# A change to a kernel

A Trainium2 kernel in Tile. Each change is traced through the code before it is run; then its result is given, and at the end why.

## The inputs

From the reference program:

~~~python
D_MODEL = 1024
BATCH = 1
SEQ = 1024
DEPTH = 2
A_HEADS = 4
A_KEY_DIM = 128
A_VAL_DIM = 128
A_KEY_WIDTH = A_HEADS * A_KEY_DIM
A_WIDTH = A_HEADS * A_VAL_DIM
HGRN_CHUNK = 64
B_WIDTH = D_MODEL - A_WIDTH
B_BLOCKS = 8
B_BLOCK_DIM = B_WIDTH // B_BLOCKS
B_CONV = 4
RG_C = 8.0
C_HEADS = 16
C_HEAD_DIM = D_MODEL // C_HEADS
Q_BLOCK = 128
D_FF = 2816
FFN_CONV = 3
EPS = 1e-6
N_EVEN = (DEPTH + 1) // 2
N_ODD = DEPTH // 2
EVEN_SIZES = (A_KEY_WIDTH, A_KEY_WIDTH, A_WIDTH, A_WIDTH, B_WIDTH, B_WIDTH)
EVEN_IN = sum(EVEN_SIZES)
ODD_SIZES = (D_MODEL, D_MODEL, D_MODEL, C_HEADS)
ODD_IN = sum(ODD_SIZES)
kernel_name = 'hybrid_hgrn2_rglru_fox_convffn'
_drawn_inputs = setup_inputs
def setup_inputs(seed: int = 0) -> dict:
    key = jax.random.key(seed)
    ks = jax.random.split(key, 20)
    f32 = jnp.float32
    nrm = jax.random.normal
    a0 = jax.random.uniform(ks[11], (N_EVEN, B_WIDTH), f32, 0.9 ** (1.0 / RG_C), 0.999 ** (1.0 / RG_C))
    return {
        'x': nrm(ks[0], (BATCH, SEQ, D_MODEL), f32),
        'norm_gains': 1.0 + 0.1 * nrm(ks[1], (DEPTH, 4, D_MODEL), f32),
        'even_w_in': nrm(ks[2], (N_EVEN, D_MODEL, EVEN_IN), f32) * D_MODEL ** -0.5,
        'hgrn_lb_logits': 0.1 * nrm(ks[3], (DEPTH + 1, A_KEY_WIDTH), f32),
        'hgrn_norm': 1.0 + 0.1 * nrm(ks[4], (N_EVEN, A_WIDTH), f32),
        'rg_conv_w': nrm(ks[5], (N_EVEN, B_CONV, B_WIDTH), f32) * B_CONV ** -0.5,
        'rg_conv_b': 0.01 * nrm(ks[6], (N_EVEN, B_WIDTH), f32),
        'rg_wa': nrm(ks[7], (N_EVEN, B_BLOCKS, B_BLOCK_DIM, B_BLOCK_DIM), f32) * B_BLOCK_DIM ** -0.5,
        'rg_ba': 0.01 * nrm(ks[8], (N_EVEN, B_WIDTH), f32),
        'rg_wx': nrm(ks[9], (N_EVEN, B_BLOCKS, B_BLOCK_DIM, B_BLOCK_DIM), f32) * B_BLOCK_DIM ** -0.5,
        'rg_bx': 0.01 * nrm(ks[10], (N_EVEN, B_WIDTH), f32),
        'rg_lambda': jnp.log(a0) - jnp.log1p(-a0),
        'even_w_out': nrm(ks[12], (N_EVEN, A_WIDTH + B_WIDTH, D_MODEL), f32) * (A_WIDTH + B_WIDTH) ** -0.5,
        'odd_w_in': nrm(ks[13], (N_ODD, D_MODEL, ODD_IN), f32) * D_MODEL ** -0.5,
        'fox_f_bias': jax.random.uniform(ks[14], (N_ODD, C_HEADS), f32, 1.0, 5.0),
        'odd_w_out': nrm(ks[15], (N_ODD, D_MODEL, D_MODEL), f32) * D_MODEL ** -0.5,
        'ffn_w_up': nrm(ks[16], (DEPTH, D_MODEL, 2 * D_FF), f32) * D_MODEL ** -0.5,
        'ffn_conv_w': nrm(ks[17], (DEPTH, FFN_CONV, 2 * D_FF), f32) * FFN_CONV ** -0.5,
        'ffn_conv_b': 0.01 * nrm(ks[18], (DEPTH, 2 * D_FF), f32),
        'ffn_w_down': nrm(ks[19], (DEPTH, D_FF, D_MODEL), f32) * D_FF ** -0.5,
    }
def setup_inputs(seed=0):
    import zlib
    import numpy as np
    out = dict(_drawn_inputs(seed))
    spreads = {}
    factors = {'hgrn_lb_logits': 8.0, 'rg_ba': 34.946, 'rg_bx': 25.755, 'ffn_conv_b': 4.76}
    for name, (base, spread) in spreads.items():
        noise = np.random.default_rng([zlib.crc32(name.encode()), seed]).standard_normal(out[name].shape)
        drawn = base * np.exp(spread * noise) if base else spread * noise
        out[name] = __import__('jax').numpy.asarray(drawn.astype(out[name].dtype))
    for name, factor in factors.items():
        out[name] = (out[name] * factor).astype(out[name].dtype)
    return out
~~~

## The kernel

This version passes the check below. Parts that the changes do not touch are left out, as marked.

~~~python
from contextlib import ExitStack
import concourse.bass as bass
import concourse.tile as tile
from concourse import mybir
from concourse.masks import make_identity
from concourse._compat import with_exitstack
F32 = mybir.dt.float32
F32R = mybir.dt.float32r
I32 = mybir.dt.int32
BF16 = mybir.dt.bfloat16
U8 = mybir.dt.uint8
AF = mybir.ActivationFunctionType
ALU = mybir.AluOpType
AX = mybir.AxisListType
PSUM = bass.MemoryType.PSUM
DRAM = bass.MemoryType.DRAM
P = 128
D = 1024
T = 1024
KT = D // P
HT = 512
NH = T // HT
DFF = 2816
FT = DFF // P
EPS = 1e-6
NEG = -3.0e38
NSLOT = 23
NHALF = 11
KEY_STEPS, SCORE_STEPS, GATE_STEPS, MIX_STEPS, OUT_STEPS = 26, 8, 14, 20, 20
NORM_STEPS, DOWN_NORM_STEPS, TURN_STEPS = ((36, 46), (36, 30)), (36, 56), 2
AHEAD = 6
HF = FT // 2
PASSES = ((0, 1), (2, 3)), ((0, 1), (2,), (3,))
# ... lines 34 to 54 left out
):
    nc = tc.nc
    act, dve, pe, pool = nc.scalar, nc.vector, nc.tensor, nc.gpsimd
    const = ctx.enter_context(tc.tile_pool(name="const", bufs=1))
    dram = ctx.enter_context(tc.tile_pool(name="dram", bufs=1, space=DRAM))
    small = ctx.enter_context(tc.tile_pool(name="small", bufs=3))
    psp = ctx.enter_context(tc.tile_pool(name="psp", bufs=2, space=PSUM))
    rawp = ctx.enter_context(tc.tile_pool(name="rawp", bufs=3))
    wp = ctx.enter_context(tc.tile_pool(name="wp", bufs=4))
    hpool = ctx.enter_context(tc.tile_pool(name="hpool", bufs=4))
    low = [False]
    pools = {}
    stage = [None]
    def open_stage(**bufs):
        if stage[0] is not None:
            stage[0].close()
        stage[0] = ExitStack()
        pools.clear()
        for name, n in bufs.items():
            pools[name] = stage[0].enter_context(tc.tile_pool(name=name, bufs=n, reuse_waits="tile"))
    def open_rows():
        open_stage(s4=NSLOT, s2=NHALF)
    open_rows()
    def slot(name, shape=(P, D), dt=F32):
        return pools["s4"].tile(list(shape), dt, tag="s4", name=name)
    def half_slot(name, shape=(P, HT), dt=F32):
        return pools["s2"].tile(list(shape), dt, tag="s2", name=name)
    def bank(name):
        return psp.tile([P, HT], F32, tag="b4", name=name, bufs=4)
    def pj():
        return psp.tile([P, HT], F32, tag="pj", name="pj")
    def tr():
        return psp.tile([P, 4, P], F32, tag="tr", name="tr")
    x_rows = [x[0, t * P : (t + 1) * P, :] for t in range(8)]
    out_rows = [out[0, t * P : (t + 1) * P, :] for t in range(8)]
    mids = [
        [dram.tile([P, D], F32, tag=f"mid{i}_{t}", name=f"mid{i}_{t}") for t in range(8)]
        for i in range(3)
    ]
    hidden = [
        {
            nm: [dram.tile([P, n, HT] if n > 1 else [P, HT], F32, tag=f"{nm}_{l}_{f}", name=f"{nm}_{l}_{f}") for f in range(HF)]
# ... lines 97 to 100 left out
    started = [dram.tile([P, 2, HT], F32, tag=f"started{f}", name=f"started{f}") for f in range(AHEAD)]
    ident = const.tile([P, P], F32, name="ident")
    make_identity(nc, ident)
    later = []
    def after(n, fn):
        later.append([n, fn])
    def run_later(force=False):
        for it in later:
            it[0] -= 1
        while later:
            due = [it for it in later if force or it[0] <= 0]
            if not due:
                break
            for it in due:
                later.remove(it)
                it[1]()
    def rsqrt(v, n, tagp):
        y = small.tile([P, n], F32, tag=f"ry{n}", name=f"ry_{tagp}")
        c = small.tile([P, n], F32, tag=f"rc{n}", name=f"rc_{tagp}")
        dve.tensor_scalar(
            out=y.bitcast(I32), in0=v.bitcast(I32), scalar1=-0.5, scalar2=float(0x5F3759DF),
            op0=ALU.mult, op1=ALU.add,
        )
        for _ in range(3):
            dve.tensor_tensor(out=c, in0=y, in1=y, op=ALU.mult)
            dve.scalar_tensor_tensor(out=c, in0=c, scalar=-0.5, in1=v, op0=ALU.mult, op1=ALU.mult)
            dve.scalar_tensor_tensor(out=y, in0=c, scalar=1.5, in1=y, op0=ALU.add, op1=ALU.mult)
        return y
    def log1p_into(o, e, tmp, tmp2):
        dve.tensor_scalar(out=tmp, in0=e, scalar1=2.0, scalar2=None, op0=ALU.add)
        dve.reciprocal(out=tmp, in_=tmp)
        dve.tensor_tensor(out=tmp, in0=tmp, in1=e, op=ALU.mult)
        dve.tensor_tensor(out=tmp2, in0=tmp, in1=tmp, op=ALU.mult)
        dve.tensor_scalar(out=o, in0=tmp2, scalar1=1.0 / 15.0, scalar2=None, op0=ALU.mult)
        for n in (13, 11, 9, 7, 5, 3):
            dve.scalar_tensor_tensor(out=o, in0=o, scalar=1.0 / n, in1=tmp2, op0=ALU.add, op1=ALU.mult)
        dve.scalar_tensor_tensor(out=o, in0=o, scalar=1.0, in1=tmp, op0=ALU.add, op1=ALU.mult)
    def load_split(src, a, alloc=None):
        b = HT // a
        raw = rawp.tile([P, a, b], F32, tag="raw", name="raw")
        nc.sync.dma_start(out=raw, in_=src)
        if alloc is None:
            hl = wp.tile([P, 2, a, b], F32R, tag="hl", name="hl")
        else:
            hl = alloc([P, 2, a, b])
        act.copy(hl[:, 0], raw)
        (pool if low[0] else dve).tensor_tensor(out=hl[:, 1], in0=raw, in1=hl[:, 0].bitcast(F32), op=ALU.subtract)
        return hl
    def split(hi, lo, src):
        act.copy(hi, src)
        dve.tensor_tensor(out=lo, in0=src, in1=hi.bitcast(F32), op=ALU.subtract)
    def mm3(o, wh, wl, xh, xl, start, stop, taps=False):
        pe.matmul(o, wh, xh, start=start, stop=False, skip_group_check=taps)
        pe.matmul(o, wh, xl, start=False, stop=False, skip_group_check=taps)
        pe.matmul(o, wl, xh, start=False, stop=stop, skip_group_check=taps)
    def load_cols(w, alloc=None):
        return [load_split(w[i].rearrange("p (k c) -> p k c", k=4), 4, alloc) for i in range(2)]
    def proj_steps(o, wt, h, half):
        hh, hl = h[half]
        for k in range(KT):
            w = wt[k // 4]
            mm3(o, w[:, 0, k % 4], w[:, 1, k % 4], hh[:, k, :], hl[:, k, :], k == 0, k == KT - 1)
            yield
    def proj_cols(o, wt, h, half):
        for _ in proj_steps(o, wt, h, half):
            run_later()
    def new_half(i):
        return tuple(hpool.tile([P, KT, HT], F32R, tag="hT", name=f"h{s}{i}") for s in "hl")
    def new_h():
        return [new_half(i) for i in range(NH)]
    def rows_cols():
        return [hpool.tile([P, KT, HT], F32, tag="hT", name=f"hb{i}") for i in range(NH)]
    def gain_bcast(l, i):
        gs = []
        for n in range(2):
            g = half_slot(f"gain{l}{i}")
            nc.gpsimd.dma_start(out=g, in_=gains[l, i, n * HT : (n + 1) * HT].partition_broadcast(P))
            gs.append(g)
        return gs
    def root(a, b):
        nv, y, c = (small.tile([P, 1], F32, tag=f"r{t}", name=f"r{t}") for t in "vyc")
        dve.tensor_scalar(out=a, in0=a, scalar1=D * EPS, scalar2=None, op0=ALU.add)
        dve.tensor_scalar(out=nv, in0=b, scalar1=a, scalar2=-0.5 / D, op0=ALU.add, op1=ALU.mult)
        dve.tensor_scalar(
            out=y.bitcast(I32), in0=nv.bitcast(I32), scalar1=-0.5, scalar2=float(0x5F3759DF - 2**30 - 2**22),
            op0=ALU.mult, op1=ALU.add,
        )
        for _ in range(3):
            dve.tensor_scalar(out=c, in0=y, scalar1=y, scalar2=nv, op0=ALU.mult, op1=ALU.mult)
            dve.scalar_tensor_tensor(out=y, in0=c, scalar=1.5, in1=y, op0=ALU.add, op1=ALU.mult)
        return y
    def moments(n, parts):
        if n == 1:
            return root(*parts)
        ss = small.tile([P, n], F32, tag=f"m{n}", name="ss")
        srcs = parts if isinstance(parts, list) else [parts]
        if len(srcs) == 2:
            dve.tensor_tensor(out=ss, in0=srcs[0], in1=srcs[1], op=ALU.add)
            dve.tensor_scalar(out=ss, in0=ss, scalar1=1.0 / D, scalar2=EPS, op0=ALU.mult, op1=ALU.add)
        else:
            dve.tensor_scalar(out=ss, in0=srcs[0], scalar1=1.0 / D, scalar2=EPS, op0=ALU.mult, op1=ALU.add)
        return rsqrt(ss, n, "m")
    def norm_rows(xts, g, spare=None):
        n = len(xts)
        ss = small.tile([P, n], F32, tag=f"ss{n}", name="ss")
        hts = []
        for i in range(n):
            ht = spare[i] if spare else slot("ht")
            act.activation(out=ht, in_=xts[i], func=AF.Square, accum_out=ss[:, i : i + 1])
            hts.append(ht)
        rs = moments(n, ss)
        for i in range(n):
# ... lines 213 to 219 left out
    def turns(ts, hts, h, new=None):
        new = new or tr
        def turn(t, ht, q):
            c0 = (t % 4) * P
            tp = new()
            for k in range(4):
                pe.transpose(tp[:, k, :], ht[:, (4 * q + k) * P : (4 * q + k + 1) * P], ident)
            if not isinstance(h[t // 4], tuple):
                act.copy(h[t // 4][:, 4 * q : 4 * q + 4, c0 : c0 + P], tp)
                return
            hh, hl = h[t // 4]
            split(hh[:, 4 * q : 4 * q + 4, c0 : c0 + P], hl[:, 4 * q : 4 * q + 4, c0 : c0 + P], tp)
        return [lambda t=t, ht=ht, q=q: turn(t, ht, q) for t, ht in zip(ts, hts) for q in range(2)]
    def turn_later(ts, hts, h, n, new=None, gap=TURN_STEPS):
        for i, fn in enumerate(turns(ts, hts, h, new)):
            after(n + gap * i, fn)
    def pre_norm(ts, xts, g, h):
        hts = norm_rows(xts, g)
        turn_later(ts, hts, h, NORM_STEPS[ts[0] // 4][ts[0] // 2 % 2], gap=1 if ts[0] == 6 else TURN_STEPS)
    def tok_proj(half, tiles, wsrc, xsrc, gpost, dst, tail, early, passes=((0, 1, 2, 3),), beside=None, part=None, kept={}, primed=None):
        nk = len(tiles)
        ss0 = small.tile([P, 4], F32, tag="ss0", name="ss0")
        ss1 = small.tile([P, 4], F32, tag="ss1", name="ss1")
        def product(nh, acc, ks):
            for k in ks:
                w = kept[k] if nh and k in kept else load_split(wsrc(k, nh), 1)
                if beside and nh == 0:
                    beside(k)
                at = tiles[k]
                for tt, o in acc.items():
                    ah = at[:, 0, tt * P : (tt + 1) * P]
                    al = at[:, 1, tt * P : (tt + 1) * P]
                    mm3(o, ah, al, w[:, 0, 0], w[:, 1, 0], k == ks[0], k == ks[-1])
                    run_later()
        acc = {tt: bank("dn") for tt in range(4)}
        product(0, acc, range(nk))
        y0, y1 = {}, {}
        for tt in range(4):
# ... lines 258 to 260 left out
        def squares(tts):
            for tt in tts:
                y1[tt] = slot("y1")
                if part:
                    dve.tensor_tensor(out=y1[tt][:, :HT], in0=acc[tt], in1=part[tt], op=ALU.add)
                    acc[tt] = y1[tt][:, :HT]
                junk = half_slot("junk") if len(tts) == 1 else y1[tt][:, HT:]
                act.activation(out=junk, in_=acc[tt], func=AF.Square, accum_out=ss1[:, tt : tt + 1])
        def gains(tts):
            for tt in tts:
                dve.tensor_tensor(out=y1[tt][:, HT:], in0=acc[tt], in1=gpost[1], op=ALU.mult)
        def load_res(tt):
            xt = slot("xt")
            nc.sync.dma_start(out=xt, in_=xsrc[4 * half + tt])
            return xt
        res, rest = {}, []
        for ps in passes:
            if part:
                acc = dict(enumerate([pj(), pj()] + [tr().rearrange("p a b -> p (a b)") for _ in range(2)]))
                product(1, acc, [nk - 1])
            else:
                acc = {tt: bank("dn") for tt in ps}
                product(1, acc, sorted(range(nk), key=lambda k: (k + 0.5 if k < len(kept) else (k - len(kept) + 0.7) * nk / (nk - len(kept)))))
            if early:
                squares(ps)
                if primed and ps == passes[-1]:
                    primed()
                if primed:
                    res = {tt: load_res(tt) for tt in ps}
                gains(ps)
            for n in range(0, len(ps), 2):
                tts = ps[n : n + 2]
                xts, spare = [], []
                last = len(tts) == 1
                if not early:
                    squares(tts)
                if last:
                    gains(tts)
                cols = slice(tts[0], tts[-1] + 1)
                rs = moments(len(tts), [ss0[:, cols], ss1[:, cols]])
                if not early and not last:
                    gains(tts)
                for i, tt in enumerate(tts):
                    xt = res.pop(tt) if tt in res else load_res(tt)
                    y, r = y1[tt], rs[:, i : i + 1]
# ... lines 306 to 312 left out
                    else:
                        nc.sync.dma_start(out=dst[4 * half + tt], in_=y)
                    xts.append(y)
                    spare.append(xt)
                rest.append(tail([4 * half + tt for tt in tts], xts, spare))
        for fn in rest:
            if fn:
                fn()
    def tail_to(hn, g):
        return lambda ts, xts, _: pre_norm(ts, xts, g, hn)
    def combined(raws, begun):
        a11, a12, a21, a22 = raws
        def split_of(src, eng):
            w = wp.tile([P, 2, 4, P], F32R, tag="hl", name="hl")
            act.copy(w[:, 0], src)
            eng.tensor_tensor(out=w[:, 1], in0=src, in1=w[:, 0].bitcast(F32), op=ALU.subtract)
            return w
        def mixed(eng, a, b, op):
            t = pools["ws"].tile([P, 4, P], F32, tag="ws", name="ws")
            eng.tensor_tensor(out=t, in0=a, in1=b, op=op)
            return t
        s1 = mixed(pool, a21, a22, ALU.add)
        if begun:
            s2 = mixed(dve, s1, a11, ALU.subtract)
            yield split_of(s2, dve)
            yield split_of(s1, dve)
            yield split_of(mixed(pool, a11, a21, ALU.subtract), dve)
            yield split_of(mixed(dve, a12, s2, ALU.subtract), dve)
            yield split_of(a22, dve)
            return
        yield split_of(a11, pool)
        yield split_of(s1, dve)
        s2 = mixed(dve, s1, a11, ALU.subtract)
        yield split_of(s2, dve)
        yield split_of(mixed(dve, a12, s2, ALU.subtract), dve)
        yield split_of(mixed(pool, a11, a21, ALU.subtract), dve)
        yield split_of(a12, pool)
        yield split_of(a22, dve)
    def up(l, hb, load_first, begin_down):
        cw = cws[l]
        def operand(own):
            shape = [P, 2, 4, HT]
            if own:
                return pools["ops"].tile(shape, F32R, tag="ops", name="op")
            return hpool.tile(shape, F32R, tag="hT", name="op")
        def split_k(b, k, src, eng=dve):
            act.copy(b[:, 0, k : k + 2], src)
            eng.tensor_tensor(out=b[:, 1, k : k + 2], in0=src, in1=b[:, 0, k : k + 2].bitcast(F32), op=ALU.subtract)
        def raw(f, s, i):
            own = s == 0 and "uraw" in pools
            name = "uraw" if own else "raw"
            t = (pools["uraw"] if own else rawp).tile([P, 4, P], F32, tag=name, name=name)
            nc.sync.dma_start(out=t, in_=w_up[l, s * FT + f, i].rearrange("p (k c) -> p k c", k=4))
            return t
        def tap(name="tap"):
            return pools["tap"].tile([P, HT], F32, tag="tap", name=name)
        def room(name):
            tag = "cc" if name == "c" else "cy"
            return pools[tag].tile([P, T], F32, tag=tag, name=name)
        def product(o, a, b, start):
            for k in range(4):
                mm3(o, a[:, 0, k], a[:, 1, k], b[:, 0, k], b[:, 1, k], start and k == 0, k == 3, True)
                run_later()
        def conv(s, f, c):
            ch = s * FT + f
            y = room("y")
            act.activation(out=y, in_=c, func=AF.Identity, scale=cw[:, 2, ch : ch + 1], bias=cw[:, 3, ch : ch + 1])
            for d in (1, 2):
                dve.scalar_tensor_tensor(
                    out=y[:, d:], in0=c[:, : T - d], scalar=cw[:, 2 - d, ch : ch + 1], in1=y[:, d:],
                    op0=ALU.mult, op1=ALU.add,
                )
            return y
        b11, b21 = operand(False), operand(False)
        for i, b in enumerate((b11, b21)):
            for k in (0, 2):
                split_k(b, k, hb[0][:, 4 * i + k : 4 * i + k + 2])
        first = [slice(0, HT), slice(HT, T)]
        order = [f + i * HF for f in range(HF) for i in range(2)]
        for n in range(0, AHEAD, 2):
            ws = [[], []]
            for i in range(2):
                for e, f in enumerate(order[n : n + 2]):
                    a = raw(f, 0, i)
                    w = wp.tile([P, 2, 4, P], F32R, tag="hl", name="hl")
                    act.copy(w[:, 0], a)
                    dve.tensor_tensor(out=w[:, 1], in0=a, in1=w[:, 0].bitcast(F32), op=ALU.subtract)
                    ws[e].append(w)
            xs = []
            for e in range(2):
                y, x, p1 = pj(), bank("x"), half_slot("p1")
                product(y, ws[e][0], b11, True)
                act.copy(x, y)
                act.copy(p1, y)
                nc.sync.dma_start(out=started[n + e][:, 0], in_=p1)
                xs.append(x)
            for e in range(2):
                c1 = half_slot("c1")
                product(xs[e], ws[e][1], b21, False)
                act.copy(c1, xs[e])
                nc.sync.dma_start(out=started[n + e][:, 1], in_=c1)
        run_later(True)
        open_stage(uraw=5, ws=4, cc=3, ops=4, cy=3, tap=4)
        def factors(n):
            f = order[n]
            return combined([raw(f, s, i) for s in range(2) for i in range(2)], n < AHEAD)
        ws = factors(0)
        early = [next(ws) for _ in range(2)]
        t2, t1, b22 = (operand(True) for _ in range(3))
        room2 = pools["ops"].tile([P, 2, 4, HT], F32, tag="ops", name="m")
        (h11, h21), (h12, h22) = ([[h[:, 4 * i + k : 4 * i + k + 2] for k in (0, 2)] for i in range(2)] for h in hb)
        for n in range(2):
            dve.tensor_tensor(out=h11[n], in0=h12[n], in1=h11[n], op=ALU.subtract)
            m = room2[:, 0, 2 * n : 2 * n + 2]
            dve.tensor_tensor(out=m, in0=h22[n], in1=h11[n], op=ALU.subtract)
            split_k(t2, 2 * n, m)
            dve.tensor_tensor(out=h21[n], in0=h21[n], in1=m, op=ALU.subtract)
        t3, t4 = operand(True), operand(False)
        def rest():
            for b, src in ((t1, h11), (t3, h12), (b22, h22), (t4, h21)):
                for n in range(2):
                    if b is t3:
                        dve.tensor_tensor(out=h12[n], in0=h22[n], in1=h12[n], op=ALU.subtract)
                    split_k(b, 2 * n, src[n])
                yield
        others = rest()
        next(others)
        def sums(n, g0, gt, c):
            f, d, s = order[n], hidden[l], c[:, first[0]]
            if f < HF:
                nc.sync.dma_start(out=d["a11"][f], in_=gt[:, first[0]])
                dve.tensor_tensor(out=s, in0=gt[:, first[0]], in1=gt[:, first[1]], op=ALU.subtract)
                nc.sync.dma_start(out=d["s3"][f], in_=s)
                return
            f -= HF
            nc.sync.dma_start(out=d["a2"][f], in_=gt.rearrange("p (h c) -> p h c", h=2))
            dve.tensor_tensor(out=g0[:, first[1]], in0=g0[:, first[1]], in1=gt[:, first[1]], op=ALU.add)
            dve.tensor_tensor(out=g0[:, first[0]], in0=g0[:, first[1]], in1=g0[:, first[0]], op=ALU.subtract)
            nc.sync.dma_start(out=d["s21"][f], in_=g0.rearrange("p (h c) -> p h c", h=2))
            dve.tensor_tensor(out=s, in0=gt[:, first[0]], in1=g0[:, first[0]], op=ALU.subtract)
            nc.sync.dma_start(out=d["s4"][f], in_=s)
        def begin(n):
            p1, c1 = tap("p1"), room("c")
            nc.sync.dma_start(out=p1, in_=started[n][:, 0])
            nc.sync.dma_start(out=c1[:, first[0]], in_=started[n][:, 1])
            return p1, c1
        g0 = None
        for n, f in enumerate(order):
            if n == FT - 4:
                load_first()
            more = factors(n + 1) if n + 1 < FT else begin_down()
            take, nxt = iter(early), []
            def ahead():
                nxt.append(next(more))
            y, z = pj(), bank("z")
            u2, q, c2 = tap("u2"), tap("q"), room("c")
            def second():
                dve.tensor_tensor(out=c2[:, first[1]], in0=y, in1=q, op=ALU.add)
            def third():
                dve.tensor_tensor(out=c1[:, first[1]], in0=z, in1=u2, op=ALU.add)
            if n < AHEAD:
                p1, c1 = begin(n)
                act.copy(y, p1)
                w = next(ws)
                product(y, next(take), t2, False)
                act.copy(u2, y)
                w2 = next(ws)
                product(z, next(take), t1, True)
                act.copy(q, z)
                w3 = next(ws)
                next(others, None)
                product(y, w, t3, False)
                second()
                ahead()
                next(others, None)
                product(z, w2, b22, False)
                third()
                ahead()
                next(others, None)
            else:
                c1, x, w3 = room("c"), bank("x"), None
                product(y, next(take), b11, True)
                act.copy(x, y)
                w = next(ws)
                product(z, next(take), t1, True)
                act.copy(q, z)
                w2 = next(ws)
                product(y, next(take), t2, False)
                act.copy(u2, y)
                w3 = next(ws)
                product(z, w, b22, False)
                third()
                w4 = next(ws)
                product(y, w2, t3, False)
                second()
                ahead()
                product(x, w3, b21, False)
                w3 = w4
                act.copy(c1[:, first[0]], x)
                ahead()
            gt = conv(0, f, c1)
            act.activation(out=gt, in_=gt, func=AF.Gelu_apprx_tanh)
            product(y, w3, t4, False)
            act.copy(c2[:, first[0]], y)
            if n + 1 >= AHEAD:
                ahead()
            vl = conv(1, f, c2)
            dve.tensor_tensor(out=gt, in0=gt, in1=vl, op=ALU.mult)
            sums(n, g0, gt, c1)
            g0, ws, early = gt, more, nxt
        open_rows()
    def down(l, xsrc, dst, tail, primed):
# ... lines 525 to 527 left out
        passes = PASSES[last]
        held, tens, kept, t2 = [None] * 4, {}, {}, {}
        made, st = [], {}
        def hold(b):
            held[b] = [hpool.tile([P, 8, HT], F32, tag="hT", name="wd"), None]
        def rest_of(b):
            held[b][1] = slot("we", (P, 2, HT))
            if b // 2 not in tens:
                tens[b // 2] = slot("wf", (P, 2, HT))
        def block(b, k):
            if k < 8:
                return held[b][0][:, k]
            return held[b][1][:, k - 8] if k < 10 else tens[b // 2][:, b % 2]
        def load_row(b, k):
            r0 = (b % 2 * HF + k) * P
            nc.sync.dma_start(out=block(b, k), in_=w_down[l, r0 : r0 + P, b // 2 * HT : (b // 2 + 1) * HT])
        b11, b21, b12, b22 = (lambda k, b=b: block(b, k) for b in range(4))
        rows = [(0, k) for k in (8, 9, 10)] + [(1, k) for k in (8, 9, 10)] + [(b, k) for b in (2, 3) for k in range(HF)]
        def less(out, a, b):
            dve.tensor_tensor(out=out, in0=a, in1=b, op=ALU.subtract)
        def make_t2(k):
            t2[k] = half_slot("t2")
            less(t2[k], b22(k), b11(k))
        def make_t4(k):
            dve.tensor_tensor(out=b21(k), in0=b21(k), in1=b11(k), op=ALU.add)
        products = [
            (lambda k: d["a11"][k], b11, None),
            (lambda k: d["a2"][k][:, 0], b21, lambda k: less(b11(k), b12(k), b11(k))),
            (lambda k: d["s21"][k][:, 0], lambda k: t2[k], make_t2),
            (lambda k: d["s21"][k][:, 1], b11, lambda k: less(b21(k), b21(k), b22(k))),
            (lambda k: d["s4"][k], b22, lambda k: less(b12(k), b22(k), b12(k))),
            (lambda k: d["s3"][k], b12, make_t4),
        ]
        steps = [(n, k, range(4)) for n in range(6) for k in range(HF)]
        steps += [(6 + p, k, tts) for p, tts in enumerate(passes) for k in range(HF)]
        raws = {}
        def fetch(i):
            n, k, tts = steps[i]
            cs = slice(tts[0] * P, (tts[-1] + 1) * P)
            src = products[n][0](k) if n < 6 else d["a2"][k][:, 1, cs]
            if i < 4:
                r = pools["uraw"].tile([P, 4, P], F32, tag="uraw", name="ar").rearrange("p a b -> p (a b)")
            elif i % 2 or i < 8:
                r = rawp.tile([P, HT], F32, tag="raw", name="ar")
# ... lines 572 to 574 left out
            nc.sync.dma_start(out=r, in_=src)
            raws[i] = r
        def keep(k):
            if k < 4 or last:
                if k % 4 == 0:
                    st["keep"] = hpool.tile([P, 4, 2, HT], F32R, tag="hT", name="kept")
                return st["keep"][:, k % 4]
            return slot("kept", (P, 2, HT), F32R) if k < 8 else None
        def make():
            i = len(made)
            if i == len(steps):
                return
            n, k, tts = steps[i]
            if i >= 4:
                for _ in range(2):
                    if rows:
                        b, kk = rows.pop(0)
                        if held[b] is None:
                            hold(b)
                        if kk >= 8 and held[b][1] is None:
                            rest_of(b)
                        load_row(b, kk)
                while st["fetched"] < min(i + 6, len(steps)):
                    fetch(st["fetched"])
                    st["fetched"] += 1
            if n < 6 and products[n][2]:
                products[n][2](k)
            r = raws.pop(i)
            a = st["ring"][:, i] if i < 4 else st["al"][i % 4]
            w_ = r.shape[-1]
            split(a[:, 0, :w_], a[:, 1, :w_], r)
            if n > 6 and k in kept:
                w = kept[k]
            else:
# ... lines 609 to 611 left out
                else:
                    w = wp.tile([P, 2, HT], F32R, tag="hl", name="hl")
                src = products[n][1](k) if n < 6 else b21(k)
                split(w[:, 0], w[:, 1], src)
            made.append((a, w))
        def early():
            st["ring"] = hpool.tile([P, 4, 2, HT], F32R, tag="hT", name="ring")
            for i in range(7):
                fetch(i)
            st["fetched"] = 7
            hold(1)
            for k in range(8):
                load_row(1, k)
            for _ in range(4):
                make()
                yield
        def load_first():
            hold(0)
            for k in range(8):
                load_row(0, k)
        def run():
# ... lines 633 to 635 left out
            sums = [[small.tile([P, 4], F32, tag=f"sq{h}{n}", name=f"sq{h}{n}", bufs=1) for n in range(2)] for h in range(2)]
            done = [0]
            def product(accs, start):
                n, _, tts = steps[done[0]]
                for k in range(HF):
                    a, w = made[done[0]]
                    done[0] += 1
                    while len(made) < min(done[0] + 3, len(steps)):
                        make()
                    for j, i in enumerate(tts):
                        cs = slice(j * P, (j + 1) * P)
                        mm3(accs[i], a[:, 0, cs], a[:, 1, cs], w[:, 0], w[:, 1], start and k == 0, k == HF - 1, True)
                        run_later()
            def square(h, n, i, src):
                act.activation(out=half_slot("junk"), in_=src, func=AF.Square, accum_out=sums[h][n][:, i : i + 1])
            def add(i, cs, o):
                dve.tensor_tensor(out=ys[i][:, cs], in0=o, in1=ys[i][:, cs], op=ALU.add)
            ya = [pj(), pj()] + [tr().rearrange("p a b -> p (a b)") for _ in range(2)]
            product(ya, True)
            for i in range(4):
                act.copy(ys[i][:, lo], ya[i])
            x = [bank("x") for _ in range(4)]
            product(x, True)
            for i in range(4):
                add(i, lo, x[i])
                square(0, 0, i, ys[i][:, lo])
            product(ya, False)
            for i in range(4):
                act.copy(ys[i][:, hi], ya[i])
            z = [bank("z") for _ in range(4)]
            product(z, True)
            for i in range(4):
                act.copy(ys[4 + i][:, hi], z[i])
            product(z, False)
            for i in range(4):
                add(i, hi, z[i])
                square(0, 1, i, ys[i][:, hi])
            def finish(h, tts):
                cols = slice(tts[0], tts[-1] + 1)
                rs = moments(len(tts), [sums[h][n][:, cols] for n in range(2)])
                xts, spare = [], []
                for i, tt in enumerate(tts):
                    xt = slot("xt")
                    nc.sync.dma_start(out=xt, in_=xsrc[4 * h + tt])
                    y, r = ys[4 * h + tt], rs[:, i : i + 1]
                    for n, cs in enumerate((lo, hi)):
                        dve.scalar_tensor_tensor(
                            out=y[:, cs], in0=y[:, cs], scalar=r, in1=gpost[n], op0=ALU.mult, op1=ALU.mult
# ... lines 684 to 709 left out
    def ffn(l, hb, xsrc, dst, tail, primed=None):
        load_first, early, run = down(l, xsrc, dst, tail, primed)
        up(l, hb, load_first, early)
        run()
    fgc = const.tile([P, 3, 4], F32, name="fgc")
    hvec = const.tile([P, 16], F32, name="hvec")
    vec = const.tile([P, 48], F32, name="vec")
    gcol = const.tile([P, KT], F32, name="gcol")
    sph = const.tile([P, 4], F32, name="sph")
    spn = const.tile([P, 4], F32, name="spn")
    cws = [const.tile([P, 4, 2 * FT], F32, name=f"cw{l}") for l in range(2)]
    ones = const.tile([P, P], F32, name="ones")
    fb = const.tile([16, 1], F32, name="fb")
    rh = const.tile([P, 4, 3], F32, name="rh")
    mask = const.tile([P, 4, P], U8, name="mask")
    cmask = const.tile([P, P], U8, name="cmask")
    negs = const.tile([P, P], F32, name="negs")
# ... lines 727 to 729 left out
    def mixer_vectors():
        lbv = vec[:, 0:12].rearrange("p (r h) -> p r h", r=3)
        mx = small.tile([P, 4], F32, tag="mx", name="mx", bufs=1)
        dve.tensor_tensor(out=mx, in0=lbv[:, 0], in1=lbv[:, 1], op=ALU.max)
        dve.tensor_tensor(out=mx, in0=mx, in1=lbv[:, 2], op=ALU.max)
        ex = small.tile([P, 3, 4], F32, tag="ex", name="ex", bufs=1)
# ... lines 736 to 746 left out
    def decay_vectors():
        lam = vec[:, 44:48]
        e = small.tile([P, 4], F32, tag="se", name="se", bufs=1)
        a1 = small.tile([P, 4], F32, tag="sa", name="sa", bufs=1)
        a2 = small.tile([P, 4], F32, tag="sb", name="sb", bufs=1)
        dve.scalar_tensor_tensor(out=e, in0=lam, scalar=-1.0, in1=lam, op0=ALU.mult, op1=ALU.min)
        act.activation(out=e, in_=e, func=AF.Exp)
        log1p_into(sph, e, a1, a2)
        dve.tensor_scalar(out=a1, in0=lam, scalar1=-1.0, scalar2=0.0, op0=ALU.mult, op1=ALU.max)
        dve.scalar_tensor_tensor(out=sph, in0=sph, scalar=2.0, in1=a1, op0=ALU.mult, op1=ALU.add)
        dve.tensor_scalar(out=sph, in0=sph, scalar1=4.0, scalar2=None, op0=ALU.mult)
        dve.tensor_scalar(out=spn, in0=sph, scalar1=-1.0, scalar2=None, op0=ALU.mult)
# ... lines 759 to 777 left out
    def value(hd, half, i):
        return vals[half][i // 2][:, i % 2, hd * P : (hd + 1) * P]
    def hgrn_blocks(hd):
        tiles = {}
        c0, c1, n1 = (fgc[:, i, hd : hd + 1] for i in range(3))
        prev = [None]
        def both(nm):
            if nm not in tiles:
                tiles[nm] = slot(nm, (P, NH, HT))
            return tiles[nm]
        def forget(half, o):
            fg = both("fg")[:, half]
            scaled(fg, o, half)
            act.activation(out=fg, in_=fg, func=AF.Tanh, scale=0.5)
            if half:
                decays()
# ... lines 794 to 808 left out
            def turn(half):
                kT = tr()
                for i in range(4):
                    pe.transpose(kT[:, i, :], both("kh")[:, half, i * P : (i + 1) * P], ident)
                act.copy(both("kt")[:, half], kT.rearrange("p a b -> p (a b)"))
            for half in range(NH):
                after(KEY_STEPS + 2 * half, lambda half=half: turn(half))
        def query(half, o):
            q, y = both("q")[:, half], half_slot("s")
            scaled(y, o, half)
            act.activation(out=q, in_=y, func=AF.Tanh, scale=0.5)
            dve.scalar_tensor_tensor(out=q, in0=q, scalar=1.0, in1=y, op0=ALU.add, op1=ALU.mult)
            dve.scalar_tensor_tensor(out=q, in0=q, scalar=0.5, in1=both("fg")[:, half], op0=ALU.mult, op1=ALU.mult)
        def gate(half, o):
            sg = both("sg")[:, half]
            scaled(sg, o, half)
            act.activation(out=sg, in_=sg, func=AF.Tanh, scale=0.5)
            after(SCORE_STEPS, lambda: scores(half))
# ... lines 827 to 858 left out
        def combine(half, states):
# ... lines 860 to 874 left out
            ss = small.tile([P, 4], F32, tag="ss4", name="ss4")
# ... lines 876 to 895 left out
    def rg_x(c):
        cc = slice(c, c + 1)
        bdw = const.tile([P, 2, P], F32, tag="bdw", name="bdw")
        nc.gpsimd.dma_start(out=bdw, in_=w_gates[c].rearrange("p (a b) -> p a b", a=2))
        xfs, gas, gxs, ws = (slot(n, (P, NH, HT)) for n in ("xf", "ga", "gx", "w"))
        def conv(half, o):
            xf, y = xfs[:, half], half_slot("s")
            scaled(y, o, half)
            o = y
            act.activation(out=xf, in_=o, func=AF.Identity, scale=cvw[:, 3, cc], bias=cvb[:, cc])
            for d in (1, 2, 3):
                wcol = cvw[:, 3 - d, cc]
                dve.scalar_tensor_tensor(
                    out=xf[:, d:], in0=o[:, : HT - d], scalar=wcol, in1=xf[:, d:], op0=ALU.mult, op1=ALU.add
                )
                if half:
                    dve.scalar_tensor_tensor(
                        out=xf[:, :d], in0=rh[:, c, 3 - d :], scalar=wcol, in1=xf[:, :d],
                        op0=ALU.mult, op1=ALU.add,
                    )
            if not half:
                dve.tensor_copy(rh[:, c, :], o[:, HT - 3 :])
            after(GATE_STEPS, lambda: gates(half))
# ... lines 919 to 936 left out
    def rg_y(c):
        def gelu(half, o):
            gy = half_slot("s")
            scaled(gy, o, half)
            act.activation(out=gy, in_=gy, func=AF.Gelu_apprx_tanh)
            def finish():
                dve.tensor_tensor(out=gy, in0=gy, in1=hs[c][:, half], op=ALU.mult)
                m = mix[4 + c][half] = slot("mix", (P, 2, HT), F32R)
                split(m[:, 0], m[:, 1], gy)
            after(MIX_STEPS, finish)
        return [(20 + c, gelu)]
    def block(evac, halves, wt, new=pj):
        for half in halves:
            o = new()
            for _ in proj_steps(o, wt, h, half):
                run_later()
            evac(half, o)
    rb = slot("rb", (P, NH, HT))
    def scaled(y, o, half):
        dve.tensor_tensor(out=y, in0=o, in1=rb[:, half], op=ALU.mult)
# ... lines 957 to 970 left out
    def root_squares(half, acc):
# ... lines 972 to 974 left out
        ss = small.tile([P, 4], F32, tag="rx", name="rx")
# ... lines 976 to 981 left out
        def spread():
            o = tr().rearrange("p a b -> p (a b)")
            pe.matmul(o, ones, acc, start=True, stop=True)
            act.copy(rb[:, half], o)
# ... lines 986 to 995 left out
        ws = []
# ... lines 997 to 1041 left out
    od = [[dram.tile([P, HT], F32, tag=f"od{j}_{i}", name=f"od{j}_{i}") for i in range(NH)] for j in range(8)]
    qa = dram.tile([16, 4, T], F32, tag="qa", name="qa")
    ka = dram.tile([16, 4, T], F32, tag="ka", name="ka")
    zd = dram.tile([16, T], F32, tag="zd", name="zd")
    gs = {}
    def gate_setup():
# ... lines 1048 to 1053 left out
        wr = rawp.tile([P, KT, 16], F32, tag="raw", name="wfr")
# ... lines 1055 to 1071 left out
    def gate_logits(half):
        wf = gs["wf"]
        o = pj()
        hh, hl = h3[half]
        for k in range(KT):
            pe.matmul(o, wf[:, k, :], hh[:, k, :], start=(k == 0), stop=False)
            pe.matmul(o, wf[:, k, :], hl[:, k, :], start=False, stop=(k == KT - 1))
        zt = half_slot("zt", (16, HT))
        act.copy(zt, o[32:48, :])
        dve.scalar_tensor_tensor(out=zt, in0=o[0:16, :], scalar=fb, in1=zt, op0=ALU.add, op1=ALU.add)
        nc.sync.dma_start(out=zd[:, half * HT : (half + 1) * HT], in_=zt)
    def gate_sums():
        z, e, s1, s2, ls = gs["seg"][:5]
        nc.sync.dma_start(out=z, in_=zd.rearrange("h (s c) -> (h s) c", c=P))
        dve.scalar_tensor_tensor(out=e, in0=z, scalar=-1.0, in1=z, op0=ALU.mult, op1=ALU.min)
        act.activation(out=e, in_=e, func=AF.Exp)
        log1p_into(ls, e, s1, s2)
        dve.tensor_scalar(out=z, in0=z, scalar1=0.0, scalar2=None, op0=ALU.min)
        dve.scalar_tensor_tensor(out=ls, in0=ls, scalar=-2.0, in1=z, op0=ALU.mult, op1=ALU.add)
        dve.tensor_tensor_scan(s1, ones, ls, 0.0, ALU.mult, ALU.add)
    def gate_rows():
        s1, pfx, c, crs = gs["seg"][2], gs["seg"][6], gs["seg"][7], gs["crs"]
        off = pj()
        pe.matmul(off[:, 0:2], pfx, s1[:, P - 2 : P], start=True, stop=True)
        offs = small.tile([P, 1], F32, tag="offs", name="offs", bufs=1)
# ... lines 1097 to 1111 left out
    bufs = {}
    def qkv_slots(par, nm):
        if (par, nm) not in bufs:
            if nm == "v":
                bufs[par, nm] = [slot("v", (P, 8, P), F32R) for _ in range(2)]
            else:
                bufs[par, nm] = [[slot(f"{nm}{n}", (P, T), F32R) for _ in range(2)] for n in range(2)]
        return bufs[par, nm]
    MINE = [slice(0, 64), slice(64, 128)]
    def evac_q(j, half, o):
        cs = slice(half * HT, (half + 1) * HT)
        q1, q2 = proj[j]["q"]
        for i in range(2):
            mine, oth = MINE[i], MINE[1 - i]
            act.mul(q1[i][mine, cs], o[mine, :], 0.125)
            nc.sync.dma_start(out=q1[i][oth, cs].bitcast(F32), in_=q1[i][mine, cs].bitcast(F32))
            dve.scalar_tensor_tensor(
                out=q2[i][0:64, cs], in0=o[mine, :], scalar=0.125,
                in1=q1[i][mine, cs].bitcast(F32), op0=ALU.mult, op1=ALU.subtract,
            )
    def evac_k(j, half, o):
        cs = slice(half * HT, (half + 1) * HT)
        k1, k2 = proj[j]["k"]
        for i in range(2):
            mine, oth = MINE[i], MINE[1 - i]
            act.copy(k1[i][mine, cs], o[mine, :])
            nc.sync.dma_start(out=k2[i][0:64, cs].bitcast(F32), in_=k1[i][mine, cs].bitcast(F32))
            dve.tensor_tensor(
                out=k1[i][oth, cs], in0=o[mine, :], in1=k1[i][mine, cs].bitcast(F32), op=ALU.subtract
            )
# ... lines 1142 to 1145 left out
        def finish():
            t = tr() if j == 7 else pj().rearrange("p (a b) -> p a b", b=P)
            for i in range(4):
                pe.transpose(t[:, i, :], vT[:, i * P : (i + 1) * P], ident)
            kb = slice(4 * half, 4 * half + 4)
            for i in range(2):
                mine, oth = MINE[i], MINE[1 - i]
                split(vs[i][:, kb, mine], vs[i][:, kb, oth], t[:, :, mine])
            if half:
                proj[j]["ready"] = True
        after(4, finish)
    EVAC = {"q": evac_q, "k": evac_k, "v": evac_v}
    COL = {"q": 0, "k": 8, "v": 16}
    def project(j, order):
        pr = proj[j] = {"ready": False, "scores": False}
        ws = {}
        def fetch(nm):
            alloc = None
            if j == 0 and nm == "v":
                alloc = lambda shape: slot("w0", shape, F32R)
            ws[nm] = load_cols(w_qkv[COL[nm] + j], alloc)
            pr[nm] = qkv_slots(j % 2, nm)
# ... lines 1168 to 1183 left out
    def aug(j):
        for nm, src in (("q", qa), ("k", ka)):
            for i in range(2):
                nc.sync.dma_start(out=proj[j][nm][1][i][64:68, :].bitcast(F32), in_=src[2 * j + i])
    GORD = [(0, 0), (1, 3), (0, 1), (1, 2), (1, 1), (0, 2), (1, 0), (0, 3)]
    GLAST = [(0, 0), (1, 1), (1, 0), (0, 1), (1, 3), (0, 2), (1, 2), (0, 3)]
    LOOK, LOOKLAST = 3, 6
    def attention():
# ... lines 1192 to 1199 left out
        nxt, cnt = 10**9, 0
# ... lines 1201 to 1209 left out
        def score(gi, b, c0):
# ... lines 1211 to 1216 left out
            if c0 == 0:
                st["nm"] = small.tile([P, 2], F32, tag="nm", name="nm", bufs=6)
                st["sm"] = small.tile([P, 2], F32, tag="sm", name="sm", bufs=6)
# ... lines 1220 to 1287 left out
        at = 0
# ... lines 1289 to 1302 left out
    EARLY = 2
    def load_mix(half, j):
        m = ms[half][j] = slot("m1", (P, 2, HT), F32R)
        oj = rawp.tile([P, HT], F32, tag="raw", name="oj")
        nc.sync.dma_start(out=oj, in_=od[j][half])
        act.copy(m[:, 0], oj)
        pool.tensor_tensor(out=m[:, 1], in0=oj, in1=m[:, 0].bitcast(F32), op=ALU.subtract)
    def out1(k, nh):
        return w_out1[k * P : (k + 1) * P, nh * HT : (nh + 1) * HT].unsqueeze(1)
# ... lines 1312 to 1314 left out
        def fetch():
            t0, k = turns[len(ready)]
            if t0 == 0:
                load_mix(0, k)
            ready.append(load_split(out1(k, 1), 1))
        for _ in range(EARLY):
# ... lines 1321 to 1336 left out
    def fill():
        for j in range(1, 8):
            yield from project(j, [(nm, half) for nm in "qkv" for half in range(NH)])
        for _ in early_out():
            run_later()
            yield
    filler = fill()
    done = [0]
    def more(n=1):
        for _ in range(n):
            if next(filler, 0) == 0:
                return False
            done[0] += 1
        return True
# ... lines 1351 to 1379 left out
    for _ in first:
# ... lines 1381 to 1419 left out
_INS = [
# ... lines 1421 to 1423 left out
_OUTS = [((1, 1024, 1024), "float32")]
# ... lines 1425 to 1429 left out
    def blocks(w):
        lead, n = w.shape[:-2], w.shape[-1]
        w = w.reshape(*lead, 2, 4, P, n // P, P)
        d = len(lead)
        return w.transpose(*range(d), d + 3, d, d + 2, d + 1, d + 4).reshape(*lead, n // P, 2, P, 4 * P)
# ... lines 1435 to 1462 left out
def kernel(**inputs):
# ... lines 1464 to 1471 left out
    for name in _INS:
        a = _np.ascontiguousarray(laid[name])
        arrays[f"in_{name}_dram"] = a
        args.append(nc.dram_tensor(f"in_{name}_dram", a.shape, _mybir.dt.from_np(a.dtype), kind="ExternalInput").ap())
    for i, (shape, dtype) in enumerate(_OUTS):
        dt = _mybir.dt.from_np(_np.dtype(dtype))
        args.append(nc.dram_tensor(f"out_{i}_dram", shape, dt, kind="ExternalOutput").ap())
# ... lines 1479 to 1484 left out
~~~

## The check

Each version is built for the chip and then run in the instruction-level simulator with its race detector on. The run must end, and the outputs must be finite and agree with the reference within bounds. A version can fail by a data race, a semaphore race, a deadlock, NaN or inf, wrong values, a read of memory that it has not written, or a refusal by the build. The simulator fills memory that was never written with NaN and refuses most reads of bytes that still belong to an earlier tile. Tile gives a tile its slot at its first write; tiles of one tag take their slots in the order in which the code first writes them, while other ready work may be reordered; a deadlock over slots is found when the kernel is built. The race detector takes semaphore waits and drains, with what follows from them, as order. Queue order serves between TensorE's matmuls and transposes, except in the row-tile case below; on another engine it does not order a compute instruction's write after an earlier compute instruction's read, whatever the distance. It also counts as data races, when nothing orders them, two engines on one PSUM bank and 32-partition quadrant, reads included; two matmuls from different row tiles of one tiling mode into one bank and quadrant; and two Pool instructions in which different Q7 cores both read or both write the same 16 partitions, the cores being counted from each operand's start partition. A wait on an engine's compute instruction covers its earlier compute instructions. Most reads of SBUF or PSUM bytes last written under another tensor's name are refused, padding included.

## Change 1, to the kernel above

~~~diff
--- before.py
+++ after.py
@@ -320,7 +320,7 @@
                 fn()
     def tail_to(hn, g):
         return lambda ts, xts, _: pre_norm(ts, xts, g, hn)
-    def combined(raws, begun):
+    def combined(raws, begun, busy=pool):
         a11, a12, a21, a22 = raws
         def split_of(src, eng):
             w = wp.tile([P, 2, 4, P], F32R, tag="hl", name="hl")
@@ -331,12 +331,12 @@
             t = pools["ws"].tile([P, 4, P], F32, tag="ws", name="ws")
             eng.tensor_tensor(out=t, in0=a, in1=b, op=op)
             return t
-        s1 = mixed(pool, a21, a22, ALU.add)
+        s1 = mixed(busy, a21, a22, ALU.add)
         if begun:
             s2 = mixed(dve, s1, a11, ALU.subtract)
             yield split_of(s2, dve)
             yield split_of(s1, dve)
-            yield split_of(mixed(pool, a11, a21, ALU.subtract), dve)
+            yield split_of(mixed(busy, a11, a21, ALU.subtract), dve)
             yield split_of(mixed(dve, a12, s2, ALU.subtract), dve)
             yield split_of(a22, dve)
             return
@@ -396,7 +396,7 @@
                     a = raw(f, 0, i)
                     w = wp.tile([P, 2, 4, P], F32R, tag="hl", name="hl")
                     act.copy(w[:, 0], a)
-                    dve.tensor_tensor(out=w[:, 1], in0=a, in1=w[:, 0].bitcast(F32), op=ALU.subtract)
+                    (dve if n else pool).tensor_tensor(out=w[:, 1], in0=a, in1=w[:, 0].bitcast(F32), op=ALU.subtract)
                     ws[e].append(w)
             xs = []
             for e in range(2):
@@ -415,9 +415,9 @@
         open_stage(uraw=5, ws=4, cc=3, ops=4, cy=3, tap=4)
         def factors(n):
             f = order[n]
-            return combined([raw(f, s, i) for s in range(2) for i in range(2)], n < AHEAD)
-        ws = factors(0)
-        early = [next(ws) for _ in range(2)]
+            return combined([raw(f, s, i) for s in range(2) for i in range(2)], n < AHEAD, dve if n < 2 else pool)
+        made = [factors(n) for n in range(2)]
+        lead = [next(w) for w in made]
         t2, t1, b22 = (operand(True) for _ in range(3))
         room2 = pools["ops"].tile([P, 2, 4, HT], F32, tag="ops", name="m")
         (h11, h21), (h12, h22) = ([[h[:, 4 * i + k : 4 * i + k + 2] for k in (0, 2)] for i in range(2)] for h in hb)
@@ -436,7 +436,6 @@
                     split_k(b, 2 * n, src[n])
                 yield
         others = rest()
-        next(others)
         def sums(n, g0, gt, c):
             f, d, s = order[n], hidden[l], c[:, first[0]]
             if f < HF:
@@ -456,39 +455,67 @@
             nc.sync.dma_start(out=p1, in_=started[n][:, 0])
             nc.sync.dma_start(out=c1[:, first[0]], in_=started[n][:, 1])
             return p1, c1
+        begun = []
+        for n in range(2):
+            p1, c1 = begin(n)
+            y = pj()
+            act.copy(y, p1)
+            begun.append([y, bank("z"), tap("u2"), tap("q"), c1])
+        for (y, _, u2, _, _), w in zip(begun, lead):
+            product(y, w, t2, False)
+            act.copy(u2, y)
+        next(others)
+        lead = [next(w) for w in made]
+        for n, (_, z, _, q, _) in enumerate(begun):
+            product(z, lead[n], t1, True)
+            act.copy(q, z)
+            lead[n] = next(made[0])
+            next(others)
         g0 = None
         for n, f in enumerate(order):
             if n == FT - 4:
                 load_first()
-            more = factors(n + 1) if n + 1 < FT else begin_down()
-            take, nxt = iter(early), []
+            if n == 0:
+                ws, more = made
+                w, w2 = lead
+            elif n == 1:
+                more = factors(2)
+            else:
+                more = factors(n + 1) if n + 1 < FT else begin_down()
+                take = iter(early)
+            nxt = []
             def ahead():
                 nxt.append(next(more))
-            y, z = pj(), bank("z")
-            u2, q, c2 = tap("u2"), tap("q"), room("c")
+            c2 = room("c")
+            if n < 2:
+                y, z, u2, q, c1 = begun[n]
+            else:
+                y, z, u2, q = pj(), bank("z"), tap("u2"), tap("q")
             def second():
                 dve.tensor_tensor(out=c2[:, first[1]], in0=y, in1=q, op=ALU.add)
             def third():
                 dve.tensor_tensor(out=c1[:, first[1]], in0=z, in1=u2, op=ALU.add)
             if n < AHEAD:
-                p1, c1 = begin(n)
-                act.copy(y, p1)
-                w = next(ws)
-                product(y, next(take), t2, False)
-                act.copy(u2, y)
-                w2 = next(ws)
-                product(z, next(take), t1, True)
-                act.copy(q, z)
-                w3 = next(ws)
+                if n == 1:
+                    w, w2, w3 = early
+                elif n:
+                    p1, c1 = begin(n)
+                    act.copy(y, p1)
+                    w = next(ws)
+                    product(y, next(take), t2, False)
+                    act.copy(u2, y)
+                    w2 = next(ws)
+                    product(z, next(take), t1, True)
+                    act.copy(q, z)
+                if n != 1:
+                    w3 = next(ws)
                 next(others, None)
                 product(y, w, t3, False)
                 second()
                 ahead()
-                next(others, None)
                 product(z, w2, b22, False)
                 third()
                 ahead()
-                next(others, None)
             else:
                 c1, x, w3 = room("c"), bank("x"), None
                 product(y, next(take), b11, True)
@@ -514,7 +541,7 @@
             act.activation(out=gt, in_=gt, func=AF.Gelu_apprx_tanh)
             product(y, w3, t4, False)
             act.copy(c2[:, first[0]], y)
-            if n + 1 >= AHEAD:
+            if n == 0 or n + 1 >= AHEAD:
                 ahead()
             vl = conv(1, f, c2)
             dve.tensor_tensor(out=gt, in0=gt, in1=vl, op=ALU.mult)
~~~

### Trace

1. The diff, hunk by hunk.
 - `combined` gains `busy=pool`. In the `begun` branch, `s1` and `a11 - a21` are written on `busy`. Touches tag `ws` (4 slots), reads `uraw` and `raw` tiles.
 - In the first loop of `up`, the low part of `hl` goes to Pool when `n == 0`.
 - `factors` passes `dve` for `n < 2`. `made = [factors(0), factors(1)]` and `lead` take the first yield of both. Touches `uraw` (5), `raw` (3), `ws` (4), `hl` (4).
 - One `next(others)` moves later.
 - A new `begun` block: two `begin`s, two `pj` banks, two `z` banks, four `tap` results, two `c1`; then products with `t2` and `t1`, the second yields of both, and made[0]'s third and fourth.
 - The main loop takes `w, w2` from `lead` at n = 0 and `w, w2, w3` from `early` at n = 1. The `next(others, None)` calls drop from three to one.
 - The extra `ahead()` also runs at n = 0.

2. Engine legality of the moved operations. `pool.tensor_tensor(out=w[:, 1], in0=a, in1=w[:, 0].bitcast(F32))` has SBUF operands only; the Trainium skill's PSUM page bars Pool from PSUM, and no PSUM operand appears. The two `busy` operations move to VectorE with SBUF operands that all start at partition 0. Closed.

3. Operand builds. `rest()` yields after t1, t3, b22 and t4. The new block makes four draws in effect: one before the `t1` products (t1), one per trip of the second loop (t3, then b22), then the main loop at n = 0 (t4). At n = 0 `product(y, w, t3, ...)`, `product(z, w2, b22, ...)` and `product(y, w3, t4, ...)` follow their writers. At n = 1 the draw ends the generator with a default. `t4` takes an `hT` slot: four are held by hb0, hb1, b11, b21. hb1's readers are the t3 and b22 builds, both written in code before t4, so hb1 can be released to it. Closed.

4. PSUM. `pj` has 2 slots: begun y0 and y1 take both, each used again in its main trip; y2 is first written after y0's last read in trip 0. `b4` has 4 slots and only two `z` are live. `mm3(..., start and k == 0, ...)` with `False` on y continues after `act.copy(y, p1)`, and `z` starts with `True`. The bit state under y rests on earlier matmuls in the `pj` banks: the earlier `product(y, ws[e][0], b11, True)` wrote all 512 columns, 128 partitions of such banks, and the bits survive ScalarE writes per the Trainium skill's PSUM page. Between them, `pj` users inside this stage write whole banks. This one closes on that.

5. `tap` and `cc`. First writes run p1_0, p1_1, u2_0, u2_1, q_0, q_1. p1 tiles end at `act.copy(y, p1)`, so four slots hold u2_0, u2_1, q_0, q_1. `cc` holds c1_0, c1_1 and c2_0, three of three; c2_1 follows the release of a trip 0 tile after `sums`. No cycle shows here.

6. `uraw` and `raw`. In `raw`, `own = s == 0 and "uraw" in pools`, so only a11 and a12 use `uraw`; a21 and a22 use `rawp`, opened with `bufs=3`, tag `raw`. `combined([raw(...) ...])` evaluates its list when `factors` is called, so the DMAs are written in code at that point. `made` therefore writes, in tag `raw`: 0:a21, 0:a22, 1:a21, 1:a22. `uraw` needs 4 of 5. `raw` needs 4 with 3 slots. Question: can 1:a22 obtain a slot before it is needed?

7. Readers of the first three `raw` tiles, in the `begun` branch.
 - 0:a21 is read by `s1 = mixed(busy, a21, a22, ...)` and by `mixed(busy, a11, a21, ALU.subtract)`, the third yield.
 - 0:a22 is read by s1 and by `split_of(a22, dve)`, the fifth yield.
 - 1:a21 is read by 1:s1 and by made[1]'s third yield.
 A tile is released after all its accessors, so 1:a22 first waits for the third yield of made[0] at the earliest.

8. Order of code after that. `lead = [next(w) for w in made]` writes 0:s1, 0:s2, split 0:s2, then 1:s1, 1:s2, split 1:s2. 1:s1 reads 1:a22. Then `lead = [next(w) for w in made]` again, splitting 0:s1 and 1:s1. Only then does `lead[n] = next(made[0])` at n = 0 write `mixed(busy, a11, a21)` for made[0].

9. Could the scheduler move that third-yield subtract ahead, since its inputs are ready? Its output is a `ws` tile. The order of first writes in tag `ws` is 0:s1, 0:s2, 1:s1, 1:s2, 0:(a11-a21). Tiles of one tag are first written in code order, so 0:(a11-a21) cannot precede 1:s1, although a slot would be free for it as the fifth tile only after one of the first four is released anyway. Releasing 0:s1 alone would need the second split of made[0], whose `hl` tile comes after the split of 1:s2 in tag `hl`, which again follows 1:s1.

10. The cycle: 1:a22's DMA waits for a `raw` slot; the first to be freed is 0:a21's, by 0:(a11-a21); that waits, through the `ws` order, for 1:s1; 1:s1 reads 1:a22. The alternatives 0:a22 and 1:a21 are freed later still (0:a22 by the fifth yield in trip 0, 1:a21 by made[1]'s third yield). Earlier `raw` users are all done: stage one's tiles end with their splits, which leaves exactly three slots.

11. Did the earlier code carry the same four tiles? It called `factors(1)` at the head of trip 0, with 0:a21 and 0:a22 live, so the fourth DMA also waited. But `w = next(ws)`, which reads 0:a21 for the last time, preceded the first `ahead()`, the first use of 1:a22. There the wait resolved; the diff inverts that order by drawing from made[1] first. The count of three slots therefore agreed with the old order and not with the new.

12. Remaining places, briefly. `hl` with 4 slots: 0:s2, 1:s2, 0:s1, 1:s1, then made[0]'s third and fourth yields after the t2 products free the first two. Generator counts: made[1] gives two yields in the lead, then `early` for n = 1 must hold three: its third from `ahead()`, its fourth and fifth from the other two, at n = 0. `w, w2, w3 = early` then gets yields 3, 4 and 5, as wanted; made[0] gives yields 1 and 2, 3 and 4 as lead, and 5 as `w3`. The values are consistent.

13. Weighing. Space, banks, operand order and yield counts hold up. The single fault is the `raw` tag's fourth tile, needed by 1:s1 before any of its three predecessors can be released. It does not depend on timing: the order within `ws` and `raw` fixes it, and it is met when slots are assigned at build. The forecast is a deadlock over slots found while building.

Verdict before the run: it deadlocks (chance of passing: 4 in 100).

### Result

The version deadlocked.

~~~text
DeadlockException: Deadlock detected!
Tile raw_4127 (needed by I-4128, InstDMACopy from kernel.py::365) is waiting for a slot of tag 'raw' (without tag= or offset=, a tile's tag is its name) of pool 'rawp' (bufs=3); all of that tag's slots are held by raw_4117, raw_4119, raw_4125.
Tile uraw_4334 (needed by I-4335, InstDMACopy from kernel.py::365) is waiting for a slot of tag 'uraw' (without tag= or offset=, a tile's tag is its name) of pool 'uraw' (bufs=5); all of that tag's slots are held by uraw_4113, uraw_4115, uraw_4121, uraw_4123, uraw_4332.
Tile wd_7244 (needed by I-7245, InstDMACopy from kernel.py::570) is waiting for a slot of tag 'hT' of pool 'hpool' (bufs=4); all of that tag's slots are held by op_3777, op_3778, op_4158, wd_6685.
If the tiles on a line above must be live at the same time, raise bufs= for their tag or give some of them another tag.
  line 1506, in kernel: with _tile.TileContext(nc) as tc:
~~~

## Trying a fix

Steps 6 to 10 found it: raw_4127 is 1:a22; raw_4117, raw_4119 and raw_4125 are 0:a21, 0:a22 and 1:a21. `made` set it off. Two block sets need eight tiles, exactly five `uraw` plus three `raw`; 1:a22 belongs in the fifth `uraw` slot.

~~~diff
--- before.py
+++ after.py
@@ -360,5 +360,5 @@
             eng.tensor_tensor(out=b[:, 1, k : k + 2], in0=src, in1=b[:, 0, k : k + 2].bitcast(F32), op=ALU.subtract)
         def raw(f, s, i):
-            own = s == 0 and "uraw" in pools
+            own = "uraw" in pools and (s == 0 or (f, i) == (order[1], 1))
             name = "uraw" if own else "raw"
             t = (pools["uraw"] if own else rawp).tile([P, 4, P], F32, tag=name, name=name)
~~~

Both leading sets now fit at once without more space, so 1:s1 can read 1:a22 and the early draws finish. `factors(2)` meets five held `uraw` slots, but all ten yields of `made` precede it in code, so every one can be released. From trip 2 on the old four-tile pattern returns. The remaining risk is a second fault hidden by the deadlock in the `hl`, `ws`, `tap` or `pj` orders; recounting these shows no cycle. Chance of passing: 87 in 100.

The patched version passed the check.

The pass confirms that every waiting tile now gets a slot; the patched version was not run on a chip. The patch cures the fault: it changes where one tile lives, keeps both early draws and gives up only the spare `uraw` slot at that point. The order of the code stays the same, but with the spare slot taken the first `uraw` load of `factors(2)` has to wait for the release of one of the five tiles of `made`.

## Why change 1 failed

The deciding rule, stated by the check, is that tiles of one tag are first written in the order in which the code writes them, so the subtract that would free the first `raw` slot cannot move ahead of the second group's `s1`. Before the change, `w = next(ws)`, the last reader of the first group's a21, came before the first `ahead()`, so the fourth load's wait could end.

On a chip. The build stops while the instructions are being ordered, so no program exists and nothing reaches a chip.

The trace in hindsight. Steps 6 to 10 decided it and hold.

Step 3, "hb1's readers are the t3 and b22 builds", is incomplete: `in0=h12[n], in1=h11[n]` and `in0=h22[n], in1=h11[n]` read it too. Both precede t4 in code, so its conclusion stands.

Step 5, "c2_1 follows the release of a trip 0 tile after `sums`", is loose: `conv(1, f, c2)` is the last reader of c2_0 and is written before `sums`, so c2_1 need not wait for `sums`. The absence of a cycle stands.

The patched version retains the yield counts checked in step 12, and its pass bears them out.

To carry over. When a change builds a second generator's inputs before the first is drained, count the live tiles of each tag against its slots. Then check whether the second one's first draw needs a tile that only a later draw of the first can free.
